# A change to a kernel

A Trainium2 kernel in Tile. Each change is traced through the code before it is run; then its result is given, and at the end why.

## The inputs

From the reference program:

~~~python
D_MODEL = 1024
BATCH = 1
SEQ = 512
DEPTH = 1
DEC_BATCH = 8
DEC_SEQ = 1
PAST_LEN = 2048
PAGE_SIZE = 128
SSM_WIDTH = D_MODEL
SSM_GROUP = 16
SSM_GROUPS = SSM_WIDTH // SSM_GROUP
SSM_STATE = 64
SSM_CHUNK = 128
DT_MIN = 0.001
DT_MAX = 0.1
HEAD_DIM = 64
HEADS_PER_GROUP = 4
DIL_WINDOWS = (128, 512, 2048)
DIL_RATES = (1, 4, 16)
N_DIL_GROUPS = 3
ATTN_HEADS = N_DIL_GROUPS * HEADS_PER_GROUP
ATTN_WIDTH = ATTN_HEADS * HEAD_DIM
SLOT_WIDTH = HEADS_PER_GROUP * HEAD_DIM
Q_BLOCK = 128
ALIBI_MAX_EXP = 8.0
D_FF = 2816
RMS_EPS = 1e-6
IN_WIDTH = SSM_WIDTH + 3 * ATTN_WIDTH + 2 * D_MODEL
kernel_name = "hybrid_s5_dilated_attn_macaron_step"
F32 = jnp.float32
~~~

The reference program's inputs, by name, type and shape:

~~~text
x_prompt: float32 [1, 512, 1024]
x_sample: float32 [8, 1, 1024]
state_ssm_re: float32 [1, 8, 64, 64]
state_ssm_im: float32 [1, 8, 64, 64]
cache_kv_w128: float32 [1, 8, 128, 2, 4, 64]
cache_kv_w512: float32 [1, 8, 512, 2, 4, 64]
cache_kv_w2048: float32 [1, 8, 2048, 2, 4, 64]
ffn1_norm: float32 [1, 1024]
ffn1_w_gate: float32 [1, 1024, 2816]
ffn1_w_up: float32 [1, 1024, 2816]
ffn1_w_down: float32 [1, 2816, 1024]
mix_norm: float32 [1, 1024]
w_in: float32 [1, 1024, 5376]
ssm_lambda_re: float32 [1, 64, 64]
ssm_lambda_im: float32 [1, 64, 64]
ssm_b_re: float32 [1, 64, 64, 16]
ssm_b_im: float32 [1, 64, 64, 16]
ssm_c_re: float32 [1, 64, 16, 64]
ssm_c_im: float32 [1, 64, 16, 64]
ssm_d: float32 [1, 1024]
ssm_log_dt: float32 [1, 64]
w_glu: float32 [1, 1024, 1024]
q_gain: float32 [1, 64]
k_gain: float32 [1, 64]
w_proj_a: float32 [1, 1024, 1024]
w_proj_b: float32 [1, 256, 1024]
w_out: float32 [1, 1024, 1024]
ffn2_norm: float32 [1, 1024]
ffn2_w_gate: float32 [1, 1024, 2816]
ffn2_w_up: float32 [1, 1024, 2816]
ffn2_w_down: float32 [1, 2816, 1024]
~~~

## The kernel

This version passes the check below. Parts that the changes do not touch are left out, as marked.

~~~python
import math
from contextlib import ExitStack
import numpy as np
import concourse.bass as bass
import concourse.tile as tile
from concourse import mybir
from concourse.masks import make_identity
F32 = mybir.dt.float32
F32R = mybir.dt.float32r
I32 = mybir.dt.int32
AF = mybir.ActivationFunctionType
ALU = mybir.AluOpType
AX = mybir.AxisListType
PSUM = bass.MemoryType.PSUM
DRAM = bass.MemoryType.DRAM
D = 1024
DFF = 2816
NT = 520
H = 260
QW = 130
KB = 8
FB = 22
PARTS = ((0, 8), (8, 15), (15, 22))
NP = 32
CW = 144
NC = 136
LENS = (128, 512, 2048)
DILS = (1, 4, 16)
EPS = 1e-6
MAGIC = 12582912.0
WARM = 2
FIRST = (8, 0, 9, 1, 2, 10, 3, 11, 4, 5, 12, 6, 7)
K1 = 5
EARLY = 2
ENTER = 2
RB = 7
SC = 1.85
LV = (21, 22, 22, 24, 25, 25, 26, 26)
NB = (16, 17, 17, 17, 18, 18, 19, 20, 21, 22, 22, 22, 22)
AT = (23, 24, 26, 27, 27, 28, 28, 29, 29, 30, 30, 31, 31, 31, 32, 32, 33, 35, 37)
KS = (22, 23, 23, 24, 26, 26, 27, 28)
SM = (31, 31, 36, 39, 39)
YB = (29, 29, 29, 29, 29, 31, 31, 33)
NL = 12
KV = 8
GA = 3
WIN_ORDER = (8, 9, *range(8), *range(10, 42))
WR, WS, AHEAD = 2, 6, 3
def build(tc, A):
    nc = tc.nc
    V, S, G, T = nc.vector, nc.scalar, nc.gpsimd, nc.tensor
    dma = nc.sync.dma_start
    put = nc.scalar.dma_start
    later = nc.gpsimd.dma_start
    ctx = ExitStack()
    def pool(stack, name, bufs=1, space=None):
        kw = {} if space is None else {"space": space}
        return stack.enter_context(tc.tile_pool(name=name, bufs=bufs, **kw))
    cp = pool(ctx, "cp")
# ... lines 60 to 64 left out
    uD = dp.tile([KB, 128, 4, CW], F32, name="uD")
    xD = dp.tile([KB, 128, NT], F32, name="xD")
    gD = dp.tile([16, 128, NT], F32, name="gD")
    pD = dp.tile([128, NP, 2, 64], F32, name="pD")
    qD = dp.tile([128, NP, 3, 64], F32, name="qD")
    kD = dp.tile([D, 112], F32, name="kD")
    yD = dp.tile([NP, 2, 16, 4, NC], F32, name="yD")
    qkD = dp.tile([8, 1536], F32, name="qkD")
    vD = dp.tile([8, 768], F32, name="vD")
    tD = dp.tile([2, 512, 8], F32, name="tD")
    rD = dp.tile([3, NT], F32, name="rD")
    hD = dp.tile([24, NT], F32, name="hD")
    wD = dp.tile([4, 1024], F32, name="wD")
    snD = dp.tile([8, 12], F32, name="snD")
    pnD = dp.tile([32, 3], F32, name="pnD")
    state = {"big": None}
    def col(name, shape, ap):
        t = cp.tile(shape, F32, name=name)
        dma(t, ap)
        return t
    def cache_moves():
        for g in (2, 1, 0):
            n = (LENS[g] - 1) * 512
            for b in range(8):
                src = A[f"kv{g}"][b].rearrange("w f -> (w f)")[512:]
                dst = A[f"okv{g}"][b].rearrange("w f -> (w f)")[0:n]
                rows = 512 if g == 2 else 128
                w = n // rows
                src = src.rearrange("(a w) -> a w", w=w)
                dst = dst.rearrange("(a w) -> a w", w=w)
                for a in range(0, rows, 128):
                    yield dst[a:a + 128], src[a:a + 128]
    copies = cache_moves()
    def behind(t):
        pace = tp.tile([1, 2], F32, name="pace", tag="pace", bufs=2)
        ins = G.tensor_copy(pace[0:1, 0:1], t[0:1, 0:1])
        return tc.issue_after(ins.ins)
    def move_rows(t):
        mv = next(copies, None)
        if mv is not None:
            with behind(t):
                later(mv[0], mv[1])
# ... lines 107 to 124 left out
    class Ring:
        def __init__(self, tiles):
            self.tiles, self.i = tiles, 0
        def next(self):
            t = self.tiles[self.i % len(self.tiles)]
            self.i += 1
            return t
    stream, ahead = units(), []
    raws = Ring([wp.tile([128, 1024], F32, name=f"wr{i}") for i in range(WR)])
    whs = Ring([wp.tile([128, 512], F32R, name=f"wh{i}") for i in range(WS)])
    wls = Ring([wp.tile([128, 512], F32R, name=f"wl{i}") for i in range(WS)])
    def wsplit(raw, w):
        h, l = whs.next()[:, 0:w], wls.next()[:, 0:w]
        S.activation(h, raw, AF.Copy)
        V.tensor_tensor(l, raw, h, ALU.subtract)
        return h, l
    def wfetch():
        ap = next(stream, None)
        if ap is None:
            return
        n = ap.shape[1]
        raw = raws.next()
        dma(raw[:, 0:n], ap)
        ahead.append([wsplit(raw[:, c:min(n, c + 512)], min(512, n - c)) for c in range(0, n, 512)])
    def whalf(i, c):
        if c == 0:
            start.append((next(stream), raws.next()))
            ahead.append([])
        ap, raw = start[i]
        dma(raw[:, c:c + 512], ap[:, c:c + 512])
        ahead[i].append(wsplit(raw[:, c:c + 512], 512))
    start = []
    def wnext():
        while len(ahead) < AHEAD:
            n = len(ahead)
            wfetch()
            if len(ahead) == n:
                break
        return ahead.pop(0)
    def bigs(stack, name, n):
        p = pool(stack, name, space=PSUM)
        return Ring([p.tile([128, 2, 512], F32, name=f"{name}{i}") for i in range(n)])
    def big():
        return state["big"].next()
    def mark(i):
        tc.stamp_issue_order_token(i.ins, "products")
    def mm(ps, w, xs, k0=0, k1=None, cut=H, halves=(0, 1), between=None):
        n = len(xs)
        for k in range(k0, n if k1 is None else k1):
            xh, xl = xs[k]
            wh, wl = w[k // 4]
            c = slice(k % 4 * 128, (k % 4 + 1) * 128)
            for j, (a, b) in enumerate(((wh, xh), (wh, xl), (wl, xh))):
                for hf in halves:
                    x = b[:, cut:NT] if hf else b[:, 0:cut]
                    i = T.matmul(ps[:, hf, 0:x.shape[1]], lhsT=a[:, c], rhs=x,
                                 start=k == 0 and j == 0, stop=k == n - 1 and j == 2)
                    mark(i)
            if between is not None and k % 2:
                next(between, None)
    def two(t):
        return t.rearrange("p (a b) -> p a b", a=2)
    def pv(ps):
        return ps[:, :, 0:H]
    def tmp(tag, bufs=2):
        return tp.tile([128, NT], F32, name="t_" + tag, tag=tag, bufs=bufs)
    def rsqrt(y, v, t, q):
        V.tensor_scalar(t.bitcast(I32), v.bitcast(I32), 1, None, op0=ALU.logical_shift_right)
        V.tensor_scalar(y.bitcast(I32), t.bitcast(I32), -1.0, float(0x5F3759DF), op0=ALU.mult, op1=ALU.add)
        V.tensor_scalar(v, v, -0.5, None, op0=ALU.mult)
        for _ in range(3):
            V.tensor_tensor(q, y, y, ALU.mult)
            V.tensor_tensor(q, q, v, ALU.mult)
            V.scalar_tensor_tensor(y, q, 1.5, y, op0=ALU.add, op1=ALU.mult)
    class Norm:
        def __init__(self, wi):
            self.wi = wi
            self.xs = []
            self.sq = []
        def add(self, x, squares=True):
            m = len(self.xs)
            w = wn[:, self.wi * KB + m:self.wi * KB + m + 1]
            xh = xp.tile([128, NT], F32R, name="xh", tag="xh", bufs=KB)
            xl = xp.tile([128, NT], F32R, name="xl", tag="xl", bufs=KB)
            S.activation(xh, x, AF.Copy, scale=w)
            V.scalar_tensor_tensor(xl, x, w, xh, op0=ALU.mult, op1=ALU.subtract)
            self.xs.append((xh, xl))
            if squares:
                self.add_square(x)
        def add_square(self, x):
            if not self.sq:
                self.acc = tp.tile([128, NT], F32, name="acc", tag="acc", bufs=1)
                S.activation(self.acc, x, AF.Square)
            else:
                sq = tmp("sq")
                S.activation(sq, x, AF.Square)
                V.tensor_tensor(self.acc, self.acc, sq, ALU.add)
            self.sq.append(x)
        def finish(self, mark=lambda i: None, urgent=False):
            self.Q = tp.tile([128, QW], F32, name="Rq", tag="Rq", bufs=1)
            ps = s1p.tile([128, 512], F32, name="s1")
# ... lines 226 to 230 left out
            R = tp.tile([128, NT], F32, name="R", tag="R", bufs=1)
# ... lines 232 to 236 left out
            for hf in range(2):
                ps = s1p.tile([128, 512], F32, name="s1")
# ... lines 239 to 243 left out
    def split(pool_, th, tl, src, bufs, scale=None):
        h = pool_.tile([128, NT], F32R, name=th, tag=th, bufs=bufs)
        l = pool_.tile([128, NT], F32R, name=tl, tag=tl, bufs=bufs)
        if scale is None:
            S.activation(h, src, AF.Copy)
            V.tensor_tensor(l, src, h, ALU.subtract)
        else:
            S.activation(h, src, AF.Copy, scale=scale)
            V.scalar_tensor_tensor(l, src, scale, h, op0=ALU.mult, op1=ALU.subtract)
        return h, l
    def ffn(pf, xs, R, X, last_x, filler, first=(), last=False):
        first = list(first)
        def product(tag, early):
# ... lines 257 to 298 left out
    ones = cp.tile([128, 32], F32, name="ones")
    V.memset(ones, 1.0)
    ps = s1p.tile([128, 512], F32, name="s1")
    for _ in range(WARM):
        mark(T.matmul(ps[0:32], lhsT=ones, rhs=ones[:, 0:1].broadcast_to([128, 512]), start=True, stop=True))
    wn = col("wn", [128, 3 * KB], A["norms"])
    X = [pf.tile([128, NT], F32, name="x", tag="x", bufs=KB) for m in range(KB)]
# ... lines 306 to 312 left out
    ident = cp.tile([128, 128], F32, name="ident")
# ... lines 314 to 320 left out
        for ps, w in zip(first, w2):
# ... lines 322 to 328 left out
    def ssm_build():
        t32 = lambda name: sb.tile([128, NP], F32, name=name)
# ... lines 331 to 336 left out
        bre, bim, cre, cim = (sb.tile([128, NP, 16], F32, name=n) for n in ("bre", "bim", "cre", "cim"))
        for t, n in ((bre, "b_re"), (bim, "b_im"), (cre, "c_re"), (cim, "c_im")):
            dma(t, A[n].rearrange("p (a b) -> p a b", b=16))
        zer = sb.tile([16, 48], F32, name="zer")
        G.memset(zer, 0.0)
        later(kD.rearrange("(a c) f -> c a f", c=16)[:, :, 0:48], zer.unsqueeze(1).broadcast_to([16, 64, 48]))
        dsk = sb.tile([128, KB], F32, name="dsk")
        dma(dsk, A["dskip"])
        eye = sb.tile([128, 16], F32, name="eye")
# ... lines 346 to 348 left out
        def exp(out, x):
            V.tensor_scalar(a, x, -87.0, 88.0, op0=ALU.max, op1=ALU.min)
            V.tensor_scalar(b, a, 1.4426950408889634, MAGIC, op0=ALU.mult, op1=ALU.add)
            V.tensor_scalar(b, b, -MAGIC, None, op0=ALU.add)
            V.scalar_tensor_tensor(a, b, -0.693359375, a, op0=ALU.mult, op1=ALU.add)
            V.scalar_tensor_tensor(a, b, 2.12194440054690583e-4, a, op0=ALU.mult, op1=ALU.add)
            V.tensor_scalar(c, a, 1.0 / 5040, None, op0=ALU.mult)
            for n in (720, 120, 24, 6, 2, 1):
                V.scalar_tensor_tensor(c, c, 1.0 / n, a, op0=ALU.add, op1=ALU.mult)
            V.tensor_scalar(e.bitcast(I32), b, 8388608.0, 127 * 8388608.0, op0=ALU.mult, op1=ALU.add)
            V.scalar_tensor_tensor(out, c, 1.0, e, op0=ALU.add, op1=ALU.mult)
# ... lines 360 to 371 left out
        V.tensor_scalar(c, b, 0.5, MAGIC, op0=ALU.mult, op1=ALU.add)
# ... lines 373 to 383 left out
        V.scalar_tensor_tensor(c, c, 1.0, th, op0=ALU.add, op1=ALU.mult)
# ... lines 385 to 389 left out
        wq = [sb.tile([128, NP, 5], F32, name=n) for n in ("wqr", "wqi")]
# ... lines 391 to 394 left out
        V.scalar_tensor_tensor(wr[1], e, 1.0, b, op0=ALU.add, op1=ALU.mult)
# ... lines 396 to 410 left out
        yield
        def cmul(orr, oi, ar, ai, br, bi, t1, t2):
            V.tensor_tensor(t1, ar, br, ALU.mult)
            V.tensor_tensor(t2, ai, bi, ALU.mult)
            V.tensor_tensor(orr, t1, t2, ALU.subtract)
            V.tensor_tensor(t1, ar, bi, ALU.mult)
            V.tensor_tensor(t2, ai, br, ALU.mult)
            V.tensor_tensor(oi, t1, t2, ALU.add)
# ... lines 419 to 434 left out
        brr, bri = (sb.tile([128, NP, 16], F32, name=n) for n in ("brr", "bri"))
        t1 = sb.tile([128, 640], F32, name="st1")
        t2 = sb.tile([128, 640], F32, name="st2")
# ... lines 438 to 441 left out
        pb = [sb.tile([128, 8, 4, 16], F32, name=n) for n in ("pbr", "pbi")]
        qb = [sb.tile([128, 8, 5, 16], F32, name=n) for n in ("qbr", "qbi")]
        bb2 = [sb.tile([128, 8, 2, 16], F32, name=n) for n in ("bpr", "bpi")]
        for t in bb2:
            G.memset(t, 0.0)
        for qt in range(4):
# ... lines 448 to 450 left out
            def wrev(t):
                w = t[:, pr, 0:4]
                r = bass.AP(tensor=w.tensor, offset=w.offset + 3, ap=[list(w.ap[0]), list(w.ap[1]), [-1, 4], [0, 16]])
                return r
# ... lines 455 to 460 left out
            for ri in range(2):
                ps = s1p.tile([128, 512], F32, name="s1")
                for j in range(4):
                    T.transpose(ps[:, j * 128:(j + 1) * 128], pb[ri][:, j * 2:j * 2 + 2].rearrange("p a s c -> p (a s c)"), ident)
                st = sb.tile([128, 512], F32, name="pst", bufs=2)
# ... lines 466 to 488 left out
            for u in range(2):
                ps = s1p.tile([128, 512], F32, name="s1")
# ... lines 491 to 494 left out
                ks = sb.tile([128, 64], F32, name="ks", bufs=2)
# ... lines 496 to 506 left out
    W4, W32 = ([cp.tile([128, 2, NP], F32, name=f"{n}{i}") for i in range(2)] for n in ("W4", "W32"))
    A1 = cp.tile([128, 2, NP], F32, name="A1")
    building = ssm_build()
    def fill1():
        next(building, None)
    hold = {}
    def last1(m, c, x):
        if m == 0:
            hold["n"] = Norm(1)
        x = X[m]
        dma(xD[m], x)
        hold["n"].add(x)
    ffn(pf, n1.xs, R1, X, last1, fill1, first)
    for _ in building:
        pass
# ... lines 522 to 527 left out
    qkp = pool(mid, "qkp")
    atp = pool(mid, "atp")
    n2 = hold["n"]
    R2 = n2.finish(urgent=True)
    sel = atp.tile([128, 46], F32, name="sel")
    dma(sel, A["sel"])
    ss = sp.tile([128, 512], F32, name="sb", tag="sb")
    qk = []
    def qk_block(b, between=None):
        ps = big()
        mm(ps, wnext(), n2.xs, between=between)
        t = qkp.tile([128, NT], F32, name="qk", tag="qk", bufs=12)
        S.activation(two(t), pv(ps), AF.Copy)
        qk.append(t)
        sq = tmp("sq")
        S.activation(sq, t, AF.Square)
        for q in range(4):
            T.matmul(ss[q * 32:q * 32 + 24, 0:QW], lhsT=sel[:, 22 - 2 * b:46 - 2 * b], rhs=sq[:, q * QW:(q + 1) * QW],
                     start=b == 0, stop=b == 11)
    qk_block(0)
    qk_block(1)
    ssm = ExitStack()
    smp = pool(ssm, "smp")
    NH = NP // 2
    XS = [smp.tile([128, 2, NH, 145], F32, name=f"XS{h}") for h in range(2)]
    for ri, n in enumerate(("x0_re", "x0_im")):
        for h in range(2):
            dma(XS[h][:, ri, :, 0:8], A[n].rearrange("p (a b) -> p a b", b=8)[:, h * NH:(h + 1) * NH])
    for h in range(2):
        V.memset(XS[h][:, :, :, 8:9], 0.0)
    def uload(u):
        t = smp.tile([128, 4, CW], F32, name="ut", tag="ut", bufs=2)
        later(t, uD[u])
        return t
    mts = Ring([smp.tile([128, 12, 128], F32, name=f"mt{i}") for i in range(3)])
    for t in mts.tiles:
        G.memset(t[0:64, :, 64:128], 0.0)
        G.memset(t[64:128, :, 0:64], 0.0)
    def mload(ap, u, q):
        n = ap.shape[2]
        t = mts.next()
        for g2 in range(2):
            r = slice(g2 * 64, g2 * 64 + 64)
            q(t[r, 0:4 * n, r], ap[r, u * 4:u * 4 + 4].rearrange("p a n c -> p (a n) c"))
        return t
    def bank():
        return s1p.tile([128, 512], F32, name="s1")[:, 0:3 * NC].rearrange("p (a b) -> p a b", b=NC)
    def entry():
        for u in range(NP // 4):
            ut, mp = uload(u), mload(pD, u, later)
            for a in range(4):
                p = u * 4 + a
                ps = bank()
                for ri in range(2):
                    mark(T.matmul(ps[:, ri], lhsT=mp[:, a * 2 + ri], rhs=ut[:, a, 8:CW], start=True, stop=True))
                S.activation(XS[p // NH][:, :, p % NH, 9:145], ps[:, 0:2], AF.Copy)
                yield
    entering = entry()
    def scan(h):
        X, pr = XS[h], slice(h * NH, (h + 1) * NH)
        sums = smp.tile([128, 2, NH, 16], F32, name="sums", tag="sums", bufs=2)
        def swap(x):
            return bass.AP(tensor=x.tensor, offset=x.offset + x.ap[1][0],
                           ap=[list(x.ap[0]), [-x.ap[1][0], 2]] + [list(d) for d in x.ap[2:]])
        def advance(out, W, x, add):
            n = 1 if len(x.shape) == 3 else x.shape[3]
            t1, t2 = (tmp(t)[:, 0:2 * NH * n] for t in "ST")
            w = [c[:, :, pr] for c in W]
            if n == 1:
                t1, t2 = (t.rearrange("p (r a) -> p r a", r=2) for t in (t1, t2))
            else:
                w = [c.unsqueeze(3).broadcast_to([128, 2, NH, n]) for c in w]
                t1, t2 = (t.rearrange("p (r a b) -> p r a b", r=2, b=n) for t in (t1, t2))
            V.tensor_tensor(t1, w[0], x, ALU.mult)
            V.tensor_tensor(t2, w[1], swap(x), ALU.mult)
            V.tensor_tensor(t1, t1, t2, ALU.add)
            V.tensor_tensor(out, add, t1, ALU.add)
        def at(j):
            return X[:, :, :, 8 + j:8 + j + 121:8]
        for j in range(1, 8):
            advance(sums, W4, sums if j > 1 else at(1), at(1 + j))
            yield
        for b in range(16):
            advance(X[:, :, :, 16 + 8 * b], W32, X[:, :, :, 8 + 8 * b], sums[:, :, :, b])
            if b % 2:
                yield
        for j in range(7):
            advance(at(j + 1), W4, at(j), at(j + 1))
            yield
        x0 = [X[:, ri, :, 0:8] for ri in range(2)]
        xn = [X[:, ri, :, 137:145] for ri in range(2)]
        t = tmp("S")[:, 0:8 * NH].rearrange("p (a b) -> p a b", b=8)
        ab = lambda ri: A1[:, ri, pr].unsqueeze(2).broadcast_to([128, NH, 8])
        for o, a, b, op in ((0, 0, 0, ALU.add), (0, 1, 1, ALU.subtract), (1, 0, 1, ALU.add), (1, 1, 0, ALU.add)):
            V.tensor_tensor(t, ab(a), x0[b], ALU.mult)
            V.tensor_tensor(xn[o], xn[o], t, op)
        for ri in range(2):
            later(A["ostate"][ri][:, pr], X[:, ri, :, 136:145])
        yield
    def scans():
        lo, hi = scan(0), scan(1)
        for order in ((lo,) * 7, (lo, hi) * 8, (lo, hi) * 7 + (hi,), (lo,), (hi,) * 8):
            for x in order:
                next(x, None)
                yield
    scanning = scans()
    paced = {"n": 0, "s": 0}
    side = []
    def pace(n=1):
        paced["n"] += n
        while paced["s"] < paced["n"] * SC:
            next(scanning, None)
            paced["s"] += 1
        for at, it in side:
            while at and at[0] <= paced["n"]:
                at.pop(0)
                next(it)
    def leave():
        for u in range(NP // 4):
            mt, ut, ps = mload(qD, u, later), uload(u), big()
            X, p0 = XS[u * 4 // NH], u * 4 % NH
            for a in range(4):
                p = p0 + a
                out = ps[:, a // 2, a % 2 * NC:(a % 2 + 1) * NC]
                mark(T.matmul(out, lhsT=mt[:, a * 3], rhs=X[:, 0, p, 0:NC], start=True, stop=False))
                mark(T.matmul(out, lhsT=mt[:, a * 3 + 1], rhs=X[:, 1, p, 0:NC], start=False, stop=False))
                mark(T.matmul(out, lhsT=mt[:, a * 3 + 2], rhs=ut[:, a, 0:NC], start=False, stop=True))
            S.activation(X[:, 0, p0:p0 + 4, 0:NC].rearrange("p (x a) b -> p x a b", x=2),
                         ps[:, :, 0:2 * NC].rearrange("p x (a b) -> p x a b", b=NC), AF.Copy)
            if u % 2 == 1:
                p = u * 4 - 4
                for g2 in range(2):
                    for t in range(4):
                        r0 = g2 * 64 + t * 16
                        later(yD[p:p + 8, g2, :, t].rearrange("a k j -> k a j"), X[r0:r0 + 16, 0, p0 - 4:p0 + 4, 0:NC])
            yield
    leaving = leave()
    side.append((list(LV), leaving))
    us = Ring([atp.tile([128, 576], F32, name="us", tag="p", bufs=2).rearrange("p (s t) -> p s t", t=CW) for _ in range(2)])
    for t in us.tiles:
        G.memset(t, 0.0)
    for m in range(KB):
        ps = big()
        mm(ps, wnext(), n2.xs, between=entering if m > ENTER else None)
        u = us.next()
        for hf, c0, c1 in ((0, 0, 256), (0, 256, 260), (1, 260, 384), (1, 384, 512)):
            o = u[:, c0 // 128:(c1 + 127) // 128, 8 + c0 % 128:8 + (c1 - 1) % 128 + 1]
            src = ps[:, hf, c0 - hf * H:c1 - hf * H]
            r = R2[:, c0:c1]
            if c1 - c0 > 128:
                src, r = (x.rearrange("p (a b) -> p a b", b=128) for x in (src, r))
            else:
                o = o[:, 0]
            V.tensor_tensor(o, src, r, ALU.mult)
        for o in (u[:, 0, 0:8], u[:, 3, NC:CW]):
            V.tensor_tensor(o, ps[:, 1, 512 - H:520 - H], R2[:, 512:520], ALU.mult)
        for s in range(4):
            o = uD[m]
            later(bass.AP(tensor=o.tensor, offset=o.offset + s * 16 * 4 * CW, ap=[[64 * 4 * CW, 2], [CW, 64], [1, CW]]), u[:, s])
        if m > 5:
            pace()
    Rt = atp.tile([128, 8], F32, name="Rt")
    def columns():
        for r in range(4):
            later(Rt[r * 32:r * 32 + 32, 0:4], rD[1, r * 128:r * 128 + 128].rearrange("(i a) -> a i", a=32))
        later(Rt[:, 4:8], rD[1, 0:512].rearrange("(r n) -> n r", r=4))
    for b in range(2, 12):
        qk_block(b, entering)
        if b == RB:
            with behind(qk[b]):
                columns()
        pace()
    nq = atp.tile([128, 576], F32, name="nq", tag="p", bufs=2)
    rv, rt, rq, rs = (nq[:, i * QW:(i + 1) * QW] for i in range(4))
    V.memset(rv, 1.0)
    for q in range(4):
        r = slice(q * 32, q * 32 + 24)
        V.scalar_tensor_tensor(rv[r], ss[r, 0:QW], 1.0 / 64, n2.Q[r], op0=ALU.mult, op1=ALU.mult)
    V.tensor_tensor(rv, rv, n2.Q, ALU.mult)
    V.tensor_scalar(rv, rv, EPS, None, op0=ALU.add)
    rsqrt(rs, rv, rt, rq)
    V.tensor_tensor(rs, rs, n2.Q, ALU.mult)
    for q in range(4):
        dma(hD[:, q * QW:(q + 1) * QW], rs[q * 32:q * 32 + 24])
    def tiles(t):
        return t.rearrange("p (i r a) -> p r i a", r=4, a=32)
    def mixed(t, r):
        return t.rearrange("p (r i a) -> p r i a", r=r, a=32)
    OB = atp.tile([128, 2, 2, 512], F32, name="OB")
    room = OB.rearrange("p a l t -> p (a l t)")
    hole = {"t": room[:, 0:NT]}
    norms = [room[:, (1 + i) * NT:(2 + i) * NT] for i in range(2)]
    last = [room[:, 3 * NT:3 * NT + 96], room[:, 3 * NT + 96:3 * NT + 144]]
    def spread(b):
        for x in range(2):
            later(norms[b % 2][x * 64:x * 64 + 64], hD[2 * b + x:2 * b + x + 1].broadcast_to([64, NT]))
    def normalise(b):
        t, o, n, gain = qk[b], qk[b], norms[b % 2], gains[:, b // 6:b // 6 + 1]
        def scaled(x, y, z):
            V.scalar_tensor_tensor(x, y, gain, z, op0=ALU.mult, op1=ALU.mult)
        if b % 6 > 1:
            scaled(o[:, 0:512], n[:, 0:512], t[:, 0:512])
        else:
            o, hole["t"] = hole["t"], t
            qk[b] = o
            if b < 6:
                y, z = (x[:, 0:512].rearrange("p (r n) -> p r n", r=4) for x in (n, t))
                scaled(o[:, 0:512].rearrange("p (n r) -> p r n", r=4), y, z)
            else:
                for r in range(4):
                    scaled(tiles(o[:, 0:512])[:, r], *(mixed(x[:, 0:512], 4)[:, r] for x in (n, t)))
        scaled(last[0][:, b::12], n[:, 512:NT], t[:, 512:NT])
        if b < 10:
            spread(b + 2)
        if b >= 6:
            later(A["okT"][b - 6], qk[b][:, 0:512])
    def gate(i):
        ps = big()
        mm(ps, wnext(), n2.xs)
        t = tmp("sq")
        S.activation(two(t), pv(ps), AF.Copy)
        put(gD[i], t)
    def tokens(x):
        n = 96 - 48 * x
        pt = s1p.tile([128, 512], F32, name="s1")
        T.transpose(pt[0:n, 0:128], last[x], ident)
        o = atp.tile([128, 576], F32, name="tok", tag="p", bufs=2)[0:n, 0:128]
        S.activation(o, pt[0:n, 0:128], AF.Copy)
        later((qkD, vD)[x].rearrange("s (b f) -> (s b) f", f=128), o)
        for g in range(3):
            later(A[f"okv{g}"][:, LENS[g] - 1, x * 256:(x + 1) * 256], sampled[1 + x][:, g * 256:(g + 1) * 256])
    sampled = qkD[:, 0:768], qkD[:, 768:1536], vD
    def normal():
        for b in range(2):
            spread(b)
        for b in range(12):
            normalise(b)
            if b == 7:
                S.activation(hole["t"][:, 0:512], qk[0][:, 0:512], AF.Copy)
                qk[0] = hole["t"]
            yield
        tokens(0)
        yield
    side.append((list(NB), normal()))
    vt = atp.tile([128, 4, 768], F32, name="vt")
    for b in range(6):
        ps = big()
        mm(ps, wnext(), n2.xs, cut=256 if b < 2 else H)
        v = tmp("sq")
        if b < 2:
            for hf in range(2):
                S.activation(tiles(v[:, 0:512])[:, hf * 2:hf * 2 + 2], mixed(ps[:, hf, 0:256], 2), AF.Copy)
            S.activation(v[:, 512:520], ps[:, 1, 256:264], AF.Copy)
        else:
            S.activation(two(v), pv(ps), AF.Copy)
        pt = s1p.tile([128, 512], F32, name="s1")
        for r in range(4):
            T.transpose(pt[:, r * 128:(r + 1) * 128], v[:, r * 128:(r + 1) * 128], ident)
        for r in range(4):
            x = r if b < 2 else r + 4
            S.activation(vt[:, r, b * 128:(b + 1) * 128], pt[:, r * 128:(r + 1) * 128], AF.Copy, scale=Rt[:, x:x + 1])
        V.tensor_tensor(last[1][:, b::6], v[:, 512:520], R2[:, 512:520], ALU.mult)
        if b == 5:
            tokens(1)
        pace()
    later(A["ovt"].rearrange("r p f -> p r f"), vt)
    dist = atp.tile([128, 512], F32, name="dist")
    dma(dist, A["dist"])
    own, oth = (atp.tile([128, 2, 16, 2], F32, name=n) for n in ("own", "oth"))
    ob = []
    def attention(r):
        qc = slice(r * 128, (r + 1) * 128)
        lo = 0 if r else 128
        for hp in range(2):
            pair = [sp.tile([128, 512], F32, name="sb", tag="sb") for _ in range(2)]
            for g in range(3):
                for h2 in range(2):
                    pr = slice(h2 * 64, h2 * 64 + 64)
                    q, k = qk[g * 2 + hp], qk[6 + g * 2 + hp]
                    if g == 0:
                        o, kc = pair[h2][:, lo:256], slice(r * 128 - 128 + lo, r * 128 + 128)
                    else:
                        o, kc = pair[h2][:, 128 + g * 128:256 + g * 128], qc
                    T.matmul(o, lhsT=q[pr, qc], rhs=k[pr, kc], start=True, stop=True)
            pTs = []
            for h2 in range(2):
                h = hp * 2 + h2
                slope = -(2.0 ** (-8.0 * (h + 1) / 12))
                p = atp.tile([128, 576], F32, name="p", tag="p", bufs=2)[:, 0:512]
                V.scalar_tensor_tensor(p[:, lo:512], dist[:, lo:512], slope, pair[h2][:, lo:512], op0=ALU.mult, op1=ALU.add)
                st = own[:, :, r * 4 + h]
                if lo:
                    for l in range(2):
                        V.tensor_reduce(st[:, l, 0:1], p[:, (256 if l else lo):256 + l * 256], AX.X, ALU.max, negate=True)
                else:
                    V.tensor_reduce(st[:, :, 0], p.rearrange("p (l k) -> p l k", l=2), AX.X, ALU.max, negate=True)
                for l in range(2):
                    x = p[:, (256 if l else lo):256 + l * 256]
                    S.activation(x, x, AF.Exp, bias=st[:, l, 0:1], accum_out=st[:, l, 1:2])
                j0 = lo // 128
                pT = atp.tile([128, 4, 128], F32, name="pT", tag="pT", bufs=2)
                pt = s1p.tile([128, 512], F32, name="s1")
                for j in range(j0, 4):
                    T.transpose(pt[:, j * 128:(j + 1) * 128], p[:, j * 128:(j + 1) * 128], ident)
                S.activation(pT[:, j0:4], pt[:, lo:512].rearrange("p (a b) -> p a b", b=128), AF.Copy)
                pTs.append(pT)
                if h2:
                    po = s1p.tile([128, 512], F32, name="s1")
# ... lines 836 to 843 left out
    def exchange():
        def nat(x):
            return x.rearrange("(r n) x -> n r x", r=4)
        def mix(x):
            return x.rearrange("(n r) x -> n r x", r=4)
        for l, v in ((0, nat), (1, mix)):
            later(v(tD[l]), own[:, l].rearrange("p (r h) x -> p r (h x)", r=4))
        for l, v in ((0, nat), (1, mix)):
            later(oth[:, l].rearrange("p (r h) x -> p r (h x)", r=4), v(tD[1 - l]))
    def combine():
        w = atp.tile([128, 3, 2, 16], F32, name="w")
# ... lines 855 to 864 left out
        pt = s1p.tile([128, 512], F32, name="s1")
        T.transpose(pt[0:32, 0:128], x, ident)
        wt = atp.tile([128, 576], F32, name="wt", tag="p", bufs=2)[0:32, 0:128]
        S.activation(wt, pt[0:32, 0:128], AF.Copy)
        later(wD.rearrange("h (a n) -> (h a) n", n=128), wt)
        W = vt.rearrange("p r f -> p (r f)")[:, 0:2048].rearrange("p (a f) -> p a f", a=2)
        for h in range(4):
            later(W[h % 2 * 64:h % 2 * 64 + 64, h // 2], wD[h:h + 1].broadcast_to([64, 1024]))
        yield
        for hp in range(2):
            t = atp.tile([128, 576], F32, name="ob", tag="p", bufs=2)[:, 0:NT]
            x = OB[:, hp].rearrange("p l t -> p (l t)")
            V.tensor_tensor(x, x, W[:, hp], ALU.mult)
            V.tensor_tensor(t[:, 0:512].rearrange("p (r n) -> p r n", r=4), OB[:, hp, 1].rearrange("p (r n) -> p r n", r=4),
                            OB[:, hp, 0].rearrange("p (n r) -> p r n", r=4), ALU.add)
            ob.append(t)
        yield
    def all_attention():
        for r in range(4):
            yield from attention(r)
        exchange()
        yield
        yield from combine()
    attending = all_attention()
    ys = []
    def y_block(m):
        y = tmp("G")
        src = yD[m * 4:m * 4 + 4].rearrange("a g k t j -> (a g k) t j")
        later(y[:, 0:512].rearrange("p (t j) -> p t j", t=4), src[:, :, 8:NC])
        later(y[:, 512:520], src[:, 0, 0:8])
        q = tmp("T")
        S.activation(q, y, AF.Square)
        V.tensor_scalar(q, q, 0.044715, 1.0, op0=ALU.mult, op1=ALU.add)
        V.tensor_tensor(q, q, y, ALU.mult)
        S.activation(q, q, AF.Tanh, scale=math.sqrt(2.0 / math.pi))
        V.scalar_tensor_tensor(y, q, 1.0, y, op0=ALU.add, op1=ALU.mult)
        ys.append(split(yp, "yh", "yl", y, KB, scale=0.5))
    spare = mts.tiles.pop().rearrange("p a b -> p (a b)")
    sc = atp.tile([128, 3, 8, 4], F32, name="sc")
    def heads(t):
        return t.rearrange("p (g h d) -> p g h d", g=3, h=4)
    def cached(t, b, kv):
        for g in range(3):
            n = LENS[g] // DILS[g]
            src = A[f"kv{g}"][b].rearrange("(n d) f -> n d f", d=DILS[g])[:, 0, kv * 256:(kv + 1) * 256]
            dma(t[:, g * 256:(g + 1) * 256], src)
    def scores():
        for b in range(8):
            kt, qb = spare[:, 0:768], spare[:, 768:1536]
            cached(kt, b, 0)
            dma(qb, sampled[0][b:b + 1].broadcast_to([128, 768]))
            V.tensor_tensor(qb, qb, kt, ALU.mult)
            V.tensor_reduce(sc[:, :, b, :], heads(qb), AX.X, ALU.add)
            yield
    def samples():
        pk = sap.tile([128, 3, 32], F32, name="pk")
        sbias = sap.tile([32, 384], F32, name="sbias")
        dma(sbias, A["sbias"])
        s8 = sap.tile([8, 12], F32, name="s8")
        q8, k8, v8 = (sap.tile([128, 768], F32, name="kvt", tag="kvt", bufs=KV)[0:8] for _ in range(3))
        for i, t in enumerate((q8, k8, v8)):
            later(t, sampled[i])
        L = sap.tile([32, 388], F32, name="L")
        st = sap.tile([32, 4], F32, name="sst")
        V.tensor_tensor(q8, q8, k8, ALU.mult)
        V.tensor_reduce(s8.rearrange("p (h g) -> p g h", g=3), heads(q8), AX.X, ALU.add)
        later(snD, s8)
        later(L[:, 384:387], snD.rearrange("b (h g) -> (b h) g", g=3))
        ahead_v = []
        def value():
            b = len(ahead_v)
            if b < 8:
                ahead_v.append(sap.tile([128, 768], F32, name="kvt", tag="kvt", bufs=KV))
                cached(ahead_v[b], b, 1)
        for _ in range(KV - 3):
            value()
        yield
        pt = s1p.tile([128, 512], F32, name="s1")
        for g in range(3):
            T.transpose(pt[0:32, g * 128:(g + 1) * 128], sc[:, g].rearrange("p a b -> p (a b)"), ident)
        V.tensor_tensor(L[:, 0:384], pt[0:32, 0:384], sbias, ALU.add)
        V.tensor_reduce(st[:, 0:1], L[:, 0:387], AX.X, ALU.max, negate=True)
        S.activation(L[:, 0:387], L[:, 0:387], AF.Exp, bias=st[:, 0:1], accum_out=st[:, 1:2])
        V.reciprocal(st[:, 2:3], st[:, 1:2])
        V.tensor_scalar(L[:, 0:387], L[:, 0:387], st[:, 2:3], None, op0=ALU.mult)
        later(pnD, L[:, 384:387])
        pt = s1p.tile([128, 512], F32, name="s1")
        for g in range(3):
            T.transpose(pt[:, g * 32:(g + 1) * 32], L[:, g * 128:(g + 1) * 128], ident[0:32, 0:32])
        V.tensor_copy(pk, pt[:, 0:96].rearrange("p (a b) -> p a b", b=32))
        pn = sap.tile([8, 12], F32, name="pn")
        later(pn, pnD.rearrange("(b h) g -> b (h g)", h=4))
        yield
        V.tensor_tensor(heads(v8), heads(v8), pn.rearrange("p (h g) -> p g h", g=3).unsqueeze(3).broadcast_to([8, 3, 4, 64]), ALU.mult)
        o8 = sap.tile([8, 256], F32, name="o8")
        V.tensor_tensor(o8, v8[:, 0:256], v8[:, 256:512], ALU.add)
        V.tensor_tensor(o8, o8, v8[:, 512:768], ALU.add)
        oS = sap.tile([128, 768], F32, name="kvt", tag="kvt", bufs=KV)
        for x in range(2):
            po = sp.tile([128, 512], F32, name="sb", tag="sb")
            for g in range(3):
                for j in range(4):
                    T.matmul(po[j * 32:j * 32 + 32, 0:256], lhsT=pk[:, g], rhs=ahead_v[x * 4 + j][:, g * 256:(g + 1) * 256],
                             start=g == 0, stop=g == 2)
            S.activation(oS[:, x * 256:x * 256 + 256], po[:, 0:256], AF.Copy)
            for _ in range(4):
                value()
            yield
        own8 = sap.tile([128, 2, 8], F32, name="own8")
        pt = s1p.tile([128, 512], F32, name="s1")
        for hp in range(2):
            T.transpose(pt[:, hp * 8:hp * 8 + 8], o8[:, hp * 128:(hp + 1) * 128], ident[0:8, 0:8])
        S.activation(own8, pt[:, 0:16].rearrange("p (a b) -> p a b", b=8), AF.Copy)
        pt = s1p.tile([128, 512], F32, name="s1")
        for i in range(4):
            T.transpose(pt[:, i * 128:(i + 1) * 128], oS[:, i * 128:(i + 1) * 128], ident)
        for x in range(2):
            for hp in range(2):
                for h2 in range(2):
                    r, c = slice(h2 * 64, h2 * 64 + 64), x * 256 + hp * 128 + x * 16 + hp * 2 + h2
                    V.tensor_tensor(ob[hp][r, 512 + x * 4:516 + x * 4], pt[r, c:c + 109:36], own8[r, hp, x * 4:x * 4 + 4], ALU.add)
        yield
    def outputs():
        while len(ys) < KB:
            y_block(len(ys))
            yield
    side.append((list(AT), attending))
    side.append((list(KS), scores()))
    side.append((list(SM), samples()))
    yout = outputs()
    for i in range(16):
        gate(i)
        if i == NL:
            assert not side[0][0] and next(scanning, None) is None and not side[3][0]
            ssm.close()
            late = ExitStack()
            yp = pool(late, "yp")
            saps = ExitStack()
            sap = pool(saps, "sap")
            side.append((list(YB), yout))
        pace()
    ya = []
    for m in range(KB):
        ps = big()
        mm(ps, wnext(), ys)
        s = tmp("S")
        S.activation(two(s), pv(ps), AF.Sigmoid)
        t = tmp("T")
        V.tensor_tensor(t, ys[m][0], ys[m][1], ALU.add)
        V.tensor_tensor(t, t, s, ALU.mult)
        ya.append(split(xp, "xh", "xl", t, KB))
        pace()
    assert not any(at for at, _ in side)
    saps.close()
    sps.close()
    ring = state["big"]
    state["big"] = Ring([*bigs(bigB, "third", 1).tiles, ring.next(), ring.next()])
    obp = pool(late, "obp")
    obs = [split(obp, "oh_", "ol_", ob[hp], 2) for hp in range(2)]
    gates = []
    def gated(m):
        g = []
        for i in (m, 8 + m):
            t = obp.tile([128, NT], F32, name="gt", tag="gt", bufs=2 * GA)
            dma(t, gD[i])
            V.tensor_tensor(t, t, R2, ALU.mult)
            S.activation(t, t, AF.Sigmoid)
            g.append(t)
        gates.append(g)
    for m in range(GA - 1):
        gated(m)
    mg = []
    for m in range(KB):
        if m + GA - 1 < KB:
            gated(m + GA - 1)
        pb = big()
        mm(pb, wnext(), obs)
        pa = big()
        mm(pa, wnext(), ya)
# ... lines 1044 to 1050 left out
        ps = big()
# ... lines 1052 to 1060 left out
    X = []
    for m in range(KB):
        x = pf.tile([128, NT], F32, name="x", tag="x", bufs=KB)
# ... lines 1064 to 1066 left out
    def last2(m, c, x):
        dma(two(A["oyT"][m])[:, c], x)
# ... lines 1069 to 1072 left out
def token_order():
    c = np.arange(512)
    return 4 * (c % 128) + c // 128
def tile_order():
    c = np.arange(128)
    return 4 * (c % 32) + c // 32
def u_order():
    return np.arange(D).reshape(KB, 4, 2, 16).transpose(0, 2, 3, 1).reshape(D)
# ... lines 1081 to 1102 left out
def wlay(w):
    k, m = w.shape
    return np.ascontiguousarray(w.reshape(k // 128, 128, m // 128, 128).transpose(2, 1, 0, 3)).reshape(m // 128, 128, k)
# ... lines 1106 to 1131 left out
OUTS = {
# ... lines 1133 to 1150 left out
def kernel(**inputs):
    import concourse.bacc as bacc
    from concourse.bass_utils import run_bass_kernel_spmd
    arrays = prep(inputs)
    nc = bacc.Bacc("TRN2", target_bir_lowering=False, num_devices=1)
    aps = {n: nc.dram_tensor("in_" + n, a.shape, mybir.dt.from_np(a.dtype), kind="ExternalInput").ap() for n, a in arrays.items()}
    for n, s in OUTS.items():
        aps[n] = nc.dram_tensor("out_" + n, s, F32, kind="ExternalOutput").ap()
    with tile.TileContext(nc, schedule_with_timeline_sim=True) as tc:
        build(tc, aps)
    r = run_bass_kernel_spmd(nc, [{"in_" + n: a for n, a in arrays.items()}], core_ids=[0])
    return post({n: r.results[0]["out_" + n] for n in OUTS})
~~~

## The check

Each version is built for the chip and then run in the instruction-level simulator with its race detector on. The run must end, and the outputs must be finite and agree with the reference within bounds. A version can fail by a data race, a semaphore race, a deadlock, NaN or inf, wrong values, a read of memory that it has not written, or a refusal by the build. The simulator fills memory that was never written with NaN and refuses most reads of bytes that still belong to an earlier tile. Tile gives a tile its slot at its first write; tiles of one tag take their slots in the order in which the code first writes them, while other ready work may be reordered; a deadlock over slots is found when the kernel is built.

## Change 1, to the kernel above

~~~diff
--- before.py
+++ after.py
@@ -32,16 +32,18 @@
 FIRST = (8, 0, 9, 1, 2, 10, 3, 11, 4, 5, 12, 6, 7)
 K1 = 5
 EARLY = 2
-ENTER = 2
+ENTER = 3
 RB = 7
-SC = 1.85
-LV = (21, 22, 22, 24, 25, 25, 26, 26)
-NB = (16, 17, 17, 17, 18, 18, 19, 20, 21, 22, 22, 22, 22)
-AT = (23, 24, 26, 27, 27, 28, 28, 29, 29, 30, 30, 31, 31, 31, 32, 32, 33, 35, 37)
-KS = (22, 23, 23, 24, 26, 26, 27, 28)
-SM = (31, 31, 36, 39, 39)
-YB = (29, 29, 29, 29, 29, 31, 31, 33)
-NL = 12
+GROUPS = (16, 8, 8)
+SC = 2.3
+SG = 2.3
+LV = (14, 14, 15, 15, 17, 18, 19, 20)
+NB = (15, 15, 16, 16, 17, 17, 18, 18, 19, 19, 20, 20, 21)
+AT = (22, 23, 24, 24, 25, 25, 26, 27, 27, 28, 28, 29, 30, 30, 31, 32, 32, 33, 35)
+KS = (27, 28, 28, 29, 29, 30, 31, 31)
+SM = (32, 32, 36, 38, 38)
+YB = (25, 25, 26, 26, 27, 28, 29, 30)
+NL = 6
 KV = 8
 GA = 3
 WIN_ORDER = (8, 9, *range(8), *range(10, 42))
@@ -548,13 +550,16 @@
     qk_block(1)
     ssm = ExitStack()
     smp = pool(ssm, "smp")
-    NH = NP // 2
-    XS = [smp.tile([128, 2, NH, 145], F32, name=f"XS{h}") for h in range(2)]
+    starts = [sum(GROUPS[:h]) for h in range(3)]
+    XS = [smp.tile([128, 2, n, 160], F32, name=f"XS{h}") for h, n in enumerate(GROUPS)]
     for ri, n in enumerate(("x0_re", "x0_im")):
-        for h in range(2):
-            dma(XS[h][:, ri, :, 0:8], A[n].rearrange("p (a b) -> p a b", b=8)[:, h * NH:(h + 1) * NH])
-    for h in range(2):
+        for h in range(3):
+            dma(XS[h][:, ri, :, 0:8], A[n].rearrange("p (a b) -> p a b", b=8)[:, starts[h]:starts[h] + GROUPS[h]])
+    for h in range(3):
         V.memset(XS[h][:, :, :, 8:9], 0.0)
+    def place(p):
+        h = max(i for i in range(3) if starts[i] <= p)
+        return XS[h], p - starts[h]
     def uload(u):
         t = smp.tile([128, 4, CW], F32, name="ut", tag="ut", bufs=2)
         later(t, uD[u])
@@ -574,70 +579,79 @@
         return s1p.tile([128, 512], F32, name="s1")[:, 0:3 * NC].rearrange("p (a b) -> p a b", b=NC)
     def entry():
         for u in range(NP // 4):
-            ut, mp = uload(u), mload(pD, u, later)
+            ut, mp = uload(u), mload(pD, u, put)
             for a in range(4):
                 p = u * 4 + a
                 ps = bank()
                 for ri in range(2):
                     mark(T.matmul(ps[:, ri], lhsT=mp[:, a * 2 + ri], rhs=ut[:, a, 8:CW], start=True, stop=True))
-                S.activation(XS[p // NH][:, :, p % NH, 9:145], ps[:, 0:2], AF.Copy)
+                X, i = place(p)
+                S.activation(X[:, :, i, 24:160], ps[:, 0:2], AF.Copy)
                 yield
     entering = entry()
-    def scan(h):
-        X, pr = XS[h], slice(h * NH, (h + 1) * NH)
-        sums = smp.tile([128, 2, NH, 16], F32, name="sums", tag="sums", bufs=2)
+    def scan(h, E, tags):
+        X, n, pr = XS[h], GROUPS[h], slice(starts[h], starts[h] + GROUPS[h])
+        sums, u1, u2 = (t[:, 0:32 * n].rearrange("p (r a b) -> p r a b", r=2, b=16) for t in tags)
         def swap(x):
             return bass.AP(tensor=x.tensor, offset=x.offset + x.ap[1][0],
                            ap=[list(x.ap[0]), [-x.ap[1][0], 2]] + [list(d) for d in x.ap[2:]])
         def advance(out, W, x, add):
-            n = 1 if len(x.shape) == 3 else x.shape[3]
-            t1, t2 = (tmp(t)[:, 0:2 * NH * n] for t in "ST")
             w = [c[:, :, pr] for c in W]
-            if n == 1:
-                t1, t2 = (t.rearrange("p (r a) -> p r a", r=2) for t in (t1, t2))
+            if len(x.shape) == 3:
+                t1, t2 = u1[:, :, :, 0], u2[:, :, :, 0]
             else:
-                w = [c.unsqueeze(3).broadcast_to([128, 2, NH, n]) for c in w]
-                t1, t2 = (t.rearrange("p (r a b) -> p r a b", r=2, b=n) for t in (t1, t2))
-            V.tensor_tensor(t1, w[0], x, ALU.mult)
-            V.tensor_tensor(t2, w[1], swap(x), ALU.mult)
-            V.tensor_tensor(t1, t1, t2, ALU.add)
-            V.tensor_tensor(out, add, t1, ALU.add)
+                w = [c.unsqueeze(3).broadcast_to([128, 2, n, 16]) for c in w]
+                t1, t2 = u1, u2
+            E.tensor_tensor(t1, w[0], x, ALU.mult)
+            E.tensor_tensor(t2, w[1], swap(x), ALU.mult)
+            E.tensor_tensor(t1, t1, t2, ALU.add)
+            E.tensor_tensor(out, add, t1, ALU.add)
         def at(j):
-            return X[:, :, :, 8 + j:8 + j + 121:8]
+            return X[:, :, :, 8 + 16 * j:24 + 16 * j]
         for j in range(1, 8):
-            advance(sums, W4, sums if j > 1 else at(1), at(1 + j))
+            advance(sums if j < 7 else at(8), W4, sums if j > 1 else at(1), at(1 + j))
             yield
         for b in range(16):
-            advance(X[:, :, :, 16 + 8 * b], W32, X[:, :, :, 8 + 8 * b], sums[:, :, :, b])
+            out = X[:, :, :, 9 + b] if b < 15 else X[:, :, :, 151]
+            advance(out, W32, X[:, :, :, 8 + b], X[:, :, :, 136 + b])
             if b % 2:
                 yield
         for j in range(7):
             advance(at(j + 1), W4, at(j), at(j + 1))
             yield
         x0 = [X[:, ri, :, 0:8] for ri in range(2)]
-        xn = [X[:, ri, :, 137:145] for ri in range(2)]
-        t = tmp("S")[:, 0:8 * NH].rearrange("p (a b) -> p a b", b=8)
-        ab = lambda ri: A1[:, ri, pr].unsqueeze(2).broadcast_to([128, NH, 8])
+        xn = [X[:, ri, :, 152:160] for ri in range(2)]
+        t = u1.rearrange("p r a b -> p (r a b)")[:, 0:8 * n].rearrange("p (a b) -> p a b", b=8)
+        ab = lambda ri: A1[:, ri, pr].unsqueeze(2).broadcast_to([128, n, 8])
         for o, a, b, op in ((0, 0, 0, ALU.add), (0, 1, 1, ALU.subtract), (1, 0, 1, ALU.add), (1, 1, 0, ALU.add)):
-            V.tensor_tensor(t, ab(a), x0[b], ALU.mult)
-            V.tensor_tensor(xn[o], xn[o], t, op)
-        for ri in range(2):
-            later(A["ostate"][ri][:, pr], X[:, ri, :, 136:145])
-        yield
+            E.tensor_tensor(t, ab(a), x0[b], ALU.mult)
+            E.tensor_tensor(xn[o], xn[o], t, op)
+        yield
+    def states():
+        for h in range(3):
+            for ri in range(2):
+                dma(A["ostate"][ri][:, starts[h]:starts[h] + GROUPS[h]], XS[h][:, ri, :, 151:160])
     def scans():
-        lo, hi = scan(0), scan(1)
+        lo, hi = (scan(h, V, [tmp("G"), tmp("S"), tmp("T")]) for h in (0, 2))
         for order in ((lo,) * 7, (lo, hi) * 8, (lo, hi) * 7 + (hi,), (lo,), (hi,) * 8):
             for x in order:
                 next(x, None)
                 yield
+    OB = atp.tile([128, 2, 2, 512], F32, name="OB")
+    dist = atp.tile([128, 512], F32, name="dist")
+    room = OB.rearrange("p a l t -> p (a l t)")
+    scanning_too = scan(1, G, [room[:, 1792:2048], dist[:, 0:256], dist[:, 256:512]])
     scanning = scans()
-    paced = {"n": 0, "s": 0}
+    paced = {"n": 0, "s": 0, "g": 0}
     side = []
     def pace(n=1):
         paced["n"] += n
         while paced["s"] < paced["n"] * SC:
             next(scanning, None)
             paced["s"] += 1
+        while paced["g"] < (paced["n"] - 3) * SG:
+            next(scanning_too, None)
+            paced["g"] += 1
         for at, it in side:
             while at and at[0] <= paced["n"]:
                 at.pop(0)
@@ -645,15 +659,19 @@
     def leave():
         for u in range(NP // 4):
             mt, ut, ps = mload(qD, u, later), uload(u), big()
-            X, p0 = XS[u * 4 // NH], u * 4 % NH
+            X, p0 = place(u * 4)
             for a in range(4):
                 p = p0 + a
                 out = ps[:, a // 2, a % 2 * NC:(a % 2 + 1) * NC]
                 mark(T.matmul(out, lhsT=mt[:, a * 3], rhs=X[:, 0, p, 0:NC], start=True, stop=False))
                 mark(T.matmul(out, lhsT=mt[:, a * 3 + 1], rhs=X[:, 1, p, 0:NC], start=False, stop=False))
                 mark(T.matmul(out, lhsT=mt[:, a * 3 + 2], rhs=ut[:, a, 0:NC], start=False, stop=True))
-            S.activation(X[:, 0, p0:p0 + 4, 0:NC].rearrange("p (x a) b -> p x a b", x=2),
-                         ps[:, :, 0:2 * NC].rearrange("p x (a b) -> p x a b", b=NC), AF.Copy)
+            for x in range(2):
+                o, r = X[:, 0, p0 + 2 * x:p0 + 2 * x + 2, 0:NC], ps[:, x, 0:2 * NC].rearrange("p (a b) -> p a b", b=NC)
+                S.activation(o[:, :, 8:NC].rearrange("p a (b j) -> p a b j", j=8),
+                             r[:, :, 8:NC].rearrange("p a (j b) -> p a b j", j=8), AF.Copy)
+            S.activation(X[:, 0, p0:p0 + 4, 0:8].rearrange("p (x a) b -> p x a b", x=2),
+                         ps[:, :, 0:2 * NC].rearrange("p x (a b) -> p x a b", b=NC)[:, :, :, 0:8], AF.Copy)
             if u % 2 == 1:
                 p = u * 4 - 4
                 for g2 in range(2):
@@ -668,19 +686,14 @@
         G.memset(t, 0.0)
     for m in range(KB):
         ps = big()
-        mm(ps, wnext(), n2.xs, between=entering if m > ENTER else None)
+        mm(ps, wnext(), n2.xs, cut=256, between=entering if m > ENTER else None)
         u = us.next()
-        for hf, c0, c1 in ((0, 0, 256), (0, 256, 260), (1, 260, 384), (1, 384, 512)):
-            o = u[:, c0 // 128:(c1 + 127) // 128, 8 + c0 % 128:8 + (c1 - 1) % 128 + 1]
-            src = ps[:, hf, c0 - hf * H:c1 - hf * H]
-            r = R2[:, c0:c1]
-            if c1 - c0 > 128:
-                src, r = (x.rearrange("p (a b) -> p a b", b=128) for x in (src, r))
-            else:
-                o = o[:, 0]
-            V.tensor_tensor(o, src, r, ALU.mult)
+        for sg in range(4):
+            V.tensor_tensor(u[:, sg, 8:NC].rearrange("p (j b) -> p b j", j=8),
+                            *(x.rearrange("p (b j) -> p b j", j=8) for x in
+                              (ps[:, sg // 2, sg % 2 * 128:sg % 2 * 128 + 128], R2[:, sg * 128:sg * 128 + 128])), ALU.mult)
         for o in (u[:, 0, 0:8], u[:, 3, NC:CW]):
-            V.tensor_tensor(o, ps[:, 1, 512 - H:520 - H], R2[:, 512:520], ALU.mult)
+            V.tensor_tensor(o, ps[:, 1, 256:264], R2[:, 512:520], ALU.mult)
         for s in range(4):
             o = uD[m]
             later(bass.AP(tensor=o.tensor, offset=o.offset + s * 16 * 4 * CW, ap=[[64 * 4 * CW, 2], [CW, 64], [1, CW]]), u[:, s])
@@ -689,13 +702,12 @@
     Rt = atp.tile([128, 8], F32, name="Rt")
     def columns():
         for r in range(4):
-            later(Rt[r * 32:r * 32 + 32, 0:4], rD[1, r * 128:r * 128 + 128].rearrange("(i a) -> a i", a=32))
-        later(Rt[:, 4:8], rD[1, 0:512].rearrange("(r n) -> n r", r=4))
+            dma(Rt[r * 32:r * 32 + 32, 0:4], rD[1, r * 128:r * 128 + 128].rearrange("(i a) -> a i", a=32))
+        dma(Rt[:, 4:8], rD[1, 0:512].rearrange("(r n) -> n r", r=4))
     for b in range(2, 12):
         qk_block(b, entering)
         if b == RB:
-            with behind(qk[b]):
-                columns()
+            columns()
         pace()
     nq = atp.tile([128, 576], F32, name="nq", tag="p", bufs=2)
     rv, rt, rq, rs = (nq[:, i * QW:(i + 1) * QW] for i in range(4))
@@ -713,8 +725,6 @@
         return t.rearrange("p (i r a) -> p r i a", r=4, a=32)
     def mixed(t, r):
         return t.rearrange("p (r i a) -> p r i a", r=r, a=32)
-    OB = atp.tile([128, 2, 2, 512], F32, name="OB")
-    room = OB.rearrange("p a l t -> p (a l t)")
     hole = {"t": room[:, 0:NT]}
     norms = [room[:, (1 + i) * NT:(2 + i) * NT] for i in range(2)]
     last = [room[:, 3 * NT:3 * NT + 96], room[:, 3 * NT + 96:3 * NT + 144]]
@@ -791,7 +801,6 @@
             tokens(1)
         pace()
     later(A["ovt"].rearrange("r p f -> p r f"), vt)
-    dist = atp.tile([128, 512], F32, name="dist")
     dma(dist, A["dist"])
     own, oth = (atp.tile([128, 2, 16, 2], F32, name=n) for n in ("own", "oth"))
     ob = []
@@ -899,7 +908,6 @@
         S.activation(q, q, AF.Tanh, scale=math.sqrt(2.0 / math.pi))
         V.scalar_tensor_tensor(y, q, 1.0, y, op0=ALU.add, op1=ALU.mult)
         ys.append(split(yp, "yh", "yl", y, KB, scale=0.5))
-    spare = mts.tiles.pop().rearrange("p a b -> p (a b)")
     sc = atp.tile([128, 3, 8, 4], F32, name="sc")
     def heads(t):
         return t.rearrange("p (g h d) -> p g h d", g=3, h=4)
@@ -910,7 +918,7 @@
             dma(t[:, g * 256:(g + 1) * 256], src)
     def scores():
         for b in range(8):
-            kt, qb = spare[:, 0:768], spare[:, 768:1536]
+            kt, qb = (sap.tile([128, 768], F32, name="kvt", tag="kvt", bufs=KV) for _ in range(2))
             cached(kt, b, 0)
             dma(qb, sampled[0][b:b + 1].broadcast_to([128, 768]))
             V.tensor_tensor(qb, qb, kt, ALU.mult)
@@ -989,18 +997,19 @@
             y_block(len(ys))
             yield
     side.append((list(AT), attending))
-    side.append((list(KS), scores()))
-    side.append((list(SM), samples()))
     yout = outputs()
     for i in range(16):
         gate(i)
         if i == NL:
-            assert not side[0][0] and next(scanning, None) is None and not side[3][0]
+            assert not side[0][0] and next(scanning, None) is None and next(scanning_too, None) is None
+            states()
             ssm.close()
             late = ExitStack()
             yp = pool(late, "yp")
             saps = ExitStack()
             sap = pool(saps, "sap")
+            side.append((list(KS), scores()))
+            side.append((list(SM), samples()))
             side.append((list(YB), yout))
         pace()
     ya = []
~~~

### Trace

1. The hunks, in order.
   - Constants: ENTER 2→3; GROUPS (16, 8, 8); SC 2.3; SG 2.3; LV, NB, AT, KS, SM, YB moved; NL 12→6.
   - XS: three tiles of shape [128, 2, n, 160] in `smp`; `place(p)` maps a pair to its tile.
   - `entry`: `mload` goes through `put` (the scalar queue), and the copy writes columns 24:160.
   - `scan(h, E, tags)`: the engine and temporaries are passed in. Blocks become contiguous and sums land in `at(8)`. `states()` now holds the output DMAs.
   - `scans`: groups 0 and 2 on V, with tmp tags G, S and T. Group 1 goes on G, with temporaries in `room[:, 1792:2048]` and `dist`.
   - `pace`: a second counter `g`.
   - `leave`: `place`, and a permuting copy out.
   - u loop: `cut=256` and a permuted write of u.
   - `columns` moves to `dma` and loses `behind`.
   - OB and dist move earlier; `spare` is gone and `scores` uses `kvt`; side lists are appended at NL.

2. Column order. u takes `u[:, sg, 8:NC]` as "(j b)" from "(b j)" with j=8, so column 8+16j+b holds chunk 8b+j. `entry` reads `ut[:, a, 8:CW]` (136 columns) into 24:160. So `at(j+1)` = 24+16j : 40+16j holds the inputs of step j for all 16 blocks, and 152:160 holds the samples. Widths are 136 on both sides. With `cut=256`, half 1 is 264 columns, and `ps[:, 1, 256:264]` is tokens 512:520. This agrees.

3. Scan arithmetic. For j=7 the output is `at(8)` = 136:152, in place, with the product held in u1. Then b=0 writes column 9 from columns 8 and 136; b=14 writes 23 from 22 and 150; b=15 writes 151 from 23 and 151. Column 24 is not touched by this loop. The last loop fills `at(1)` to `at(7)`, that is 24:136. `leave` reads 0:136: samples, then states in the same permuted order as `ut[:, a, 0:NC]`. `states` sends 151:160, the final state plus the samples. The permutation is sound, and the copy out in `leave` undoes it with "(j b) -> b j".

4. Temporaries. n=16 needs 512 of 520 columns of tmp; n=8 needs 256, and room 1792:2048 lies past `last`, which ends at 3·520+144 = 1704. Does the `dist` load overtake scan 1? It has 23 working trips. `g < (n-3)*2.3` gives 23 at n=13, and `dma(dist, A["dist"])` is emitted after the six v blocks, at n=18. It is emitted after the last temporary use. The G operands are all SBUF, so the Trainium skill's PSUM page, which bars GpSimd from PSUM, is not crossed.

5. Do the entries a scan needs precede it in the code? `mm` advances `between` when `k % 2`; with eight xs that is k = 1, 3, 5, 7, so four pairs per block. `between=entering if m > ENTER else None` with ENTER=3 starts at m=4.
   - m=4: pairs 0..3. m=5: pairs 4..7. m=6: pairs 8..11.
   - The unchanged `if m > 5: pace()` first fires after m=6, giving n=1.
   - `while paced["s"] < paced["n"] * SC` with 2.3 runs at s = 0, 1, 2: three trips, all of them `lo`.

6. The first of those trips is `advance(sums, W4, at(1), at(2))` on group 0. There X is XS0 and n=16, so `E.tensor_tensor(t1, w[0], x, ALU.mult)` reads columns 24:40 of pairs 0..15. Pairs 12..15 have had only columns 0:8 (the x0 DMA) and 8:9 (the memset). Their 24:160 is first written by `S.activation(X[:, :, i, 24:160], ...)` during m=7, later in the code. Could Tile put that write first? Its dependencies follow trace order, so the later write is a write-after-read and waits for the scan. The read comes first on every schedule. Before the change, ENTER=2 put pairs 12..15 into m=6, exactly sixteen before n=1.

7. Does another line write those bytes first? The only printed writers of XS are the x0 DMAs, the memset, `entry`, `scan` and `leave`. `entering` is advanced only by `mm`, and `qk_block(0)` and `qk_block(1)` pass no `between`. Nothing else fills pairs 12..15.

8. Group 2. The first `hi` trip is item 9 of `scans`. At n=4 (after b=3), 4·2.3 = 9.2 gives ten items, so `hi` starts there. Entries by then: 16 from m=4..7 and 8 from b=2, 3, so 24. Pairs 24..31 are not yet emitted; they arrive at b=4 and b=5. The same fault recurs. Group 1 starts at n=4 needing pairs 16..23, which are just present.

9. `leave` at LV. u=0 and u=1 run at n=14, when s = 33 (32.2 rounded up). Items 24, 26, ..., 36 are `lo`'s seven last-loop trips, so 33 items reach item 32, which writes `at(5)`. `leave` reads 0:136 including `at(6)` and `at(7)`, columns 104:136, which still hold raw inputs. It then overwrites component 0 before items 34 and 36 run. That alone would give wrong values. At n=19, s=44, while `hi` finishes its last loop at item 45, so u=6 is early as well. Group 1 at n=17 and 18 is complete.

10. Remaining places. At NL=6, n=24: LV is exhausted (last 20); `scanning` has 47 items against 56 trips; `scanning_too` is finished, so the assertion holds. `scores` runs from 27 to 31 and `samples` from 32, so the kvt tiles come in order: sixteen for scores, then q8, k8, v8 and five values fill eight slots. `y_block` takes tag G from n=25, after both scans have ended. XS grows by 3840 B while the two `sums` slots, 4096 B, go away, so this change brings no space refusal in these lines.

11. Weighing. The read of step 6 is met first and is certain: vector reads of XS0 pairs 12..15, columns 24 on, bytes of that tile not yet written. Those bytes either still belong to an earlier tile, where the simulator refuses the read, or hold the NaN fill. Which pools closed before `smp` opened is in left-out lines (522 to 527). The step 9 fault would give wrong values later. The forecast is a failing run whose first fault is a read of memory not yet written.

Verdict before the run: it reads memory that it has not written, or goes out of bounds (chance of passing: 3 in 100).

### Result

The version read memory that it had not written, or went out of bounds.

~~~text
RuntimeError: Attempt to read data for sbuf tensor XS0_4788 (id: 289) accessed memory that's potentially conflicting with
  - bri_1369 (line 437, 
~~~

## Trying a fix

Steps 6, 8 and 9 hold. The message, cut after its first conflict, names a read of `XS0` over bytes of `bri` (line 437): step 6's entry shortfall in group 0. Step 8's needs 32 pairs at n=4. Step 9's needs item 39 before `leave` 0, item 46 before `leave` 6.

~~~diff
--- before.py
+++ after.py
@@ -33,10 +33,10 @@
 K1 = 5
 EARLY = 2
-ENTER = 3
+ENTER = 1
 RB = 7
 GROUPS = (16, 8, 8)
 SC = 2.3
 SG = 2.3
-LV = (14, 14, 15, 15, 17, 18, 19, 20)
+LV = (17, 17, 18, 18, 19, 19, 20, 21)
 NB = (15, 15, 16, 16, 17, 17, 18, 18, 19, 19, 20, 20, 21)
 AT = (22, 23, 24, 24, 25, 25, 26, 27, 27, 28, 28, 29, 30, 30, 31, 32, 32, 33, 35)
~~~

Entries now start at m=2, after `uD[0]` is written: 20 pairs stand at n=1 and 32 at n=4, when the third group starts. At n=17 forty items have run, at n=20 forty-six, so every `leave` follows its scan, and all eight precede n=24. No tile grows. The remaining risk is a hidden fault in the new column layout, the Pool scan or the earlier pool close; the printed lines show none. Chance of passing: 77 in 100.

The patched version passed the check.

The pass confirms that the two edits together clear the refused read and meet the check's bounds; neither edit was tested alone, and the patched version was not run on a chip. It is a cure: each scan's inputs now precede it in the code, and each `leave` follows its scan. The patch gives up `ENTER = 3` and moves every entry of `LV` one to three paces later, still ahead of the first kernel's schedule.

## Why change 1 failed

The check's rule decides it: most reads of a tile's bytes, a vector instruction's like this one among them, are refused until that tile itself has been written there, and Tile keeps the order in which the code emits read and write, so a producer emitted after its reader cannot help. The first kernel used `ENTER = 2`, so m=3 to 6 had written sixteen pairs by n=1.

For `leave` the rule is that an in-place overwrite must follow the last scan item on its pairs; the first kernel's `LV` began at n=21, with 39 items taken.

On a chip the scan would sum leftover bytes for pairs 12 to 15 in place of inputs, as the code shows; not run.

The trace in hindsight. The forecast was right. Steps 5 and 6 decided it: twelve entries by n=1, sixteen needed. Step 11 left open whether the bytes belonged to an earlier tile, resting on left-out lines; the message settles that. Step 8's shortfall in group 2 and step 9's early `leave` were not reached, since the run stopped before them. By count the patched version has neither: all 32 pairs are entered at n=4, where `hi` starts, and `leave` begins at n=17 with 40 items taken and reaches u=6 at n=20 with 46.

To carry over. When a change moves the start of a producer generator or the pace of its consumer, count producer steps at the consumer's first trip and compare them with the whole slice that trip reads. Repeat the count for each later reader of that tile, and for each write that replaces it in place.
